# A change to a kernel

A Trainium2 kernel in Tile for eight cores. Each change is traced through the code before it is run; then its result is given, and at the end why.

## The inputs

From the reference program:

~~~python
D_MODEL = 2048
BATCH = 1
SEQ = 512
DEPTH = 1
DEC_BATCH = 1
DEC_SEQ = 1024
PAST_LEN = 128
HEAD_DIM = 64
N_HEADS_A = 16
N_KV_HEADS_A = 4
GROUP_A = N_HEADS_A // N_KV_HEADS_A
WINDOW = 128
BLOCK = 128
N_HEADS_B = 8
D_A = N_HEADS_A * HEAD_DIM
D_KV_A = N_KV_HEADS_A * HEAD_DIM
D_B = N_HEADS_B * 2 * HEAD_DIM
D_MIX = D_A + D_B
SPLIT_WIDTHS = [D_A, D_KV_A, D_KV_A, D_A, D_B, D_B, D_B, D_B]
D_IN_PROJ = sum(SPLIT_WIDTHS)
SPLIT_POINTS = [int(c) for c in np.cumsum(SPLIT_WIDTHS)[:-1]]
NUM_BUCKETS = 32
MAX_DISTANCE = 128
EPS = 1e-6
kernel_name = "hymba_swa_sink_diffattn_t5bias_encoder"
_drawn_inputs = setup_float32
def setup_float32(seed: int = 0) -> dict:
    key = jax.random.key(0)
    ks = jax.random.split(key, 13)
    f32 = jnp.float32
    return {
        "x_prompt": jax.random.normal(ks[0], (BATCH, SEQ, D_MODEL), f32),
        "x_sample": jax.random.normal(ks[1], (DEC_BATCH, DEC_SEQ, D_MODEL), f32),
        "norm_g": 1.0 + 0.05 * jax.random.normal(ks[2], (DEPTH, D_MODEL), f32),
        "w_in": jax.random.normal(ks[3], (DEPTH, D_MODEL, D_IN_PROJ), f32) * D_MODEL ** -0.5,
        "w_out": jax.random.normal(ks[4], (DEPTH, D_MIX, D_MODEL), f32) * D_MIX ** -0.5,
        "sink": 0.5 * jax.random.normal(ks[5], (DEPTH, N_HEADS_A), f32),
        "lambda_q1": 0.1 * jax.random.normal(ks[6], (DEPTH, HEAD_DIM), f32),
        "lambda_k1": 0.1 * jax.random.normal(ks[7], (DEPTH, HEAD_DIM), f32),
        "lambda_q2": 0.1 * jax.random.normal(ks[8], (DEPTH, HEAD_DIM), f32),
        "lambda_k2": 0.1 * jax.random.normal(ks[9], (DEPTH, HEAD_DIM), f32),
        "subln_g": 1.0 + 0.05 * jax.random.normal(ks[10], (DEPTH, 2 * HEAD_DIM), f32),
        "rel_bias": 0.1 * jax.random.normal(ks[11], (NUM_BUCKETS, N_HEADS_A + N_HEADS_B), f32),
        "final_g": 1.0 + 0.05 * jax.random.normal(ks[12], (D_MODEL,), f32),
    }
def setup_float32(seed=0):
    import zlib
    import numpy as np
    out = dict(_drawn_inputs(seed))
    spreads = {}
    factors = {'sink': 8.0, 'lambda_q1': 6.483, 'lambda_k2': 8.0, 'subln_g': 3.083}
    for name, (base, spread) in spreads.items():
        noise = np.random.default_rng([zlib.crc32(name.encode()), seed]).standard_normal(out[name].shape)
        drawn = base * np.exp(spread * noise) if base else spread * noise
        out[name] = __import__('jax').numpy.asarray(drawn.astype(out[name].dtype))
    for name, factor in factors.items():
        out[name] = (out[name] * factor).astype(out[name].dtype)
    return out
def setup_inputs():
    return {k: jnp.asarray(v).astype(jnp.bfloat16) for k, v in setup_float32(0).items()}
~~~

## The kernel

This version passes the check below. Parts that the changes do not touch are left out, as marked.

~~~python
import numpy as np
import ml_dtypes
from concourse import bass, mybir
from concourse.libnrt import PhysicalAddress, get_dma_mask_from_physical, logical_to_physical_core_id
BF = mybir.dt.bfloat16
F32 = mybir.dt.float32
ACTF = mybir.ActivationFunctionType
OP = mybir.AluOpType
AX = mybir.AxisListType
GROUPS = [list(range(8))]
D = 2048
EPS = 1e-6
KB_ = 1024
L_MIN, L_MAX = 1e-20, 1e20
B_MIN, B_MAX = 2e-9, 5e8
def input_shard_spec():
    return {}
def _bucket(rel):
    n = abs(rel)
    if n < 8:
        b = n
    else:
        b = 15
        for lo, hi, v in ((8, 12, 8), (12, 16, 9), (16, 23, 10), (23, 32, 11), (32, 46, 12), (46, 64, 13), (64, 91, 14)):
            if lo <= n < hi:
                b = v
    return b + (16 if rel > 0 else 0)
# ... lines 28 to 45 left out
def kernel(tc, ins, outs):
# ... lines 47 to 59 left out
    u_dram = nc.dram_tensor("u_scratch", [3, 512], BF)
    u2_dram = nc.dram_tensor("u2_scratch", [3, 512], BF)
# ... lines 62 to 69 left out
    ):
        def mtile(shape, dt, name, off):
            return mp.tile(shape, dt, name=name, offset=off)
# ... lines 73 to 77 left out
        kvg = [mtile([128, 8, 4, 64], BF, "kvg0", 100 * KB_), mtile([128, 8, 4, 64], BF, "kvg1", 104 * KB_),
               kp.tile([128, 8, 4, 64], BF, name="kvg2")]
        WO_OFF = [0, 4, 8, 12, 116, 120, 124, 16, 20, 24, 28, 48, 52, 56, 32, 36]
# ... lines 81 to 84 left out
        def load_x(b):
            rows = bass.ds(pidS * 64, 64)
            x2_first[:] = [nc.sync.dma_start(out=xown[b][:], in_=xsrc[b][rows, :].rearrange("r (h c) -> (r h) c", h=2))]
        load_x(0)
        ident = kp.tile([128, 128], BF, name="ident")
        nc.scalar.dma_start(out=ident[:], in_=c_id[:, :])
        grow = kp.tile([16, 128], BF, name="grow")
        nc.sync.dma_start(out=grow[:], in_=ins["norm_g"][0].rearrange("(k p) -> k p", p=128))
        w_k = w_in.rearrange("(k p) c -> p k c", p=128)
        def load_w(k0, k1, q=nc.sync):
            sl = slice(k0, k1)
            o = []
            pid = pidS if q is nc.sync else pidA
            own = lambda c0: bass.ds(pid * 128 + c0, 128)
            kv = bass.ds((pid // 2) * 64 + (pid % 2) * 256 + 1024, 64)
            for dst, src in ((Wt[:, sl, 0:128], own(2560)), (Wt[:, sl, 128:256], own(3584)), (Wt[:, sl, 256:384], own(0)),
                             (Wg[:, sl, 0:128], own(1536)), (Wg[:, sl, 128:256], own(4608)), (Wg[:, sl, 256:384], own(5632)),
                             (Wg[:, sl, 384:448], kv)):
                o.append(q.dma_start(out=dst, in_=w_k[:, sl, src]))
            return o
        load_w(0, 4)
        w_after = load_w(8, 12)
        oh = mtile([32, 512], BF, "oh", 76 * KB_)
        nc.sync.dma_start(out=oh[:], in_=c_oh[:, :])
        mask = mtile([3, 512], F32, "mask", 77 * KB_)
        nc.sync.dma_start(out=mask[:], in_=c_mask[:, :])
        anti = kp.tile([128, 128], BF, name="anti")
        nc.sync.dma_start(out=anti[:], in_=c_anti[:, :])
        rb = kp.tile([32, 3], BF, name="rb")
        nc.sync.dma_start(out=rb[:, 0:2], in_=ins["rel_bias"][:, bass.ds(pidS * 2, 2)])
        nc.sync.dma_start(out=rb[:, 2:3], in_=ins["rel_bias"][:, bass.ds(pidS + 16, 1)])
        load_w(4, 6)
        load_x(1)
        load_w(6, 8)
        load_w(12, 14)
        bcon = kp.tile([128, 4], BF, name="bcon")
        lam4 = kp.tile([128, 4, 64], BF, name="lam4")
        subr = kp.tile([128, 128], BF, name="subr")
        pair = kp.tile([128, 128], F32, name="pair")
        def small_consts():
            first = nc.sync.dma_start(out=bcon[:, 0:1], in_=ins["rel_bias"][15:16, bass.ds(pidS + 16, 1)].partition_broadcast(128))
            nc.sync.dma_start(out=bcon[:, 1:2], in_=ins["rel_bias"][31:32, bass.ds(pidS + 16, 1)].partition_broadcast(128))
            nc.sync.dma_start(out=bcon[:, 2:4], in_=ins["sink"][0:1, bass.ds(pidS * 2, 2)].partition_broadcast(128))
            nc.sync.dma_start(out=subr[:], in_=ins["subln_g"][0:1, :].partition_broadcast(128))
            for i, n in enumerate(("lambda_q1", "lambda_k1", "lambda_q2", "lambda_k2")):
                nc.sync.dma_start(out=lam4[:, i, :], in_=ins[n][0:1, :].partition_broadcast(128))
            nc.sync.dma_start(out=pair[:], in_=c_pair[:, :])
            return first
        wz = mtile([128, 512], BF, "wz", 120 * KB_)
        nc.vector.memset(wz[:], 0.0)
        warm = kp.tile([128, 8], F32, name="warm")
        nc.vector.memset(warm[:, bass.ds((pidV // 2) * 2, 1)], 0.0)
        neghalf = kp.tile([128, 1], F32, name="neghalf")
        nc.vector.memset(neghalf[:], -0.5)
        obs = [kp.tile([128, 129], F32, name=f"ob{i}") for i in range(3)]
        for i in range(3):
            nc.vector.memset(obs[i][:, 128:129], (128 * EPS) ** 0.5)
        def warm_up(n, nm):
            dz = ps.tile([128, 512], F32, name=f"dz{nm}", tag="pv")
            for _ in range(n):
                nc.tensor.matmul(dz[:], lhsT=wz[:, 0:128], rhs=wz[:], start=True, stop=True)
        warm_up(7, 0)
        gT = kp.tile([128, 8, 2], F32, name="gT")
        pg = ps.tile([128, 16], BF, name="pg", tag="tp")
# ... lines 149 to 152 left out
        mas = [kp.tile([128, 8, 2, 32], BF, name=f"ma{u}") for u in range(6)]
        cm1 = tc.collective(replica_groups=GROUPS, shared_outs=[t[:] for t in xT] + [t[:] for t in mas[:3]] + [t[:] for t in kvg], sems=14)
        cc1 = cm1.__enter__()
        def hold(inst, until, why):
            tc.add_manual_dep(inst, until.name, mybir.DependencyInfo(mybir.DependencyClass.Sync, mybir.DependencyReason.DATA), reason=why)
        DG, SS = {}, {}
        def prep_stats(b):
            x2 = xown[b]
            junk = mtile([128, 512], BF, f"junkA{b}", 124 * KB_)
            junk2 = mtile([128, 512], BF, f"junkB{b}", 126 * KB_)
            ss = SS[b] = wk.tile([128, 2], F32, name=f"ss{b}", tag="ssx")
            nc.scalar.activation(junk[:], x2[:, 512:1024], ACTF.Square, scale=D ** -0.5, accum_out=ss[:, 0:1])
            nc.vector.tensor_tensor_reduce(out=junk2[:], in0=x2[:, 0:512], in1=x2[:, 0:512], scale=1.0 / D, scalar=0.0,
                                           op0=OP.mult, op1=OP.add, accum_out=ss[:, 1:2])
            if b == 0:
                nc.vector.tensor_copy(gT[:].rearrange("p k h -> p h k"), pg[:].rearrange("p (h k) -> p h k", h=2))
        def prep_rr(b):
            pss = ps.tile([128, 2], F32, name=f"pss{b}", tag="st" if b == 0 else "tp", bufs=2 if b == 0 else 1)
            nc.tensor.matmul(pss[:], lhsT=halves[:].rearrange("p a c -> p (a c)"), rhs=SS[b][:], start=True, stop=True)
            ms = wk.tile([128, 1], F32, name=f"ms{b}", tag="msx")
            nc.vector.tensor_scalar(ms[:], pss[:, 0:1], pss[:, 1:2], EPS, OP.add, OP.add)
            rr = wk.tile([128, 1], F32, name=f"rr{b}", tag="rrx")
            nc.gpsimd.tensor_tensor(rr[:], ms[:], neghalf[:], OP.pow)
            dg = wk.tile([128, 256], BF, name=f"dg{b}", tag="mx")
            nc.vector.tensor_scalar(dg[:, 0:128], ident[:], rr[:], None, OP.mult)
            DG[b] = dg
        def prep_tr(b, qs=(0, 1)):
            x2 = xown[b]
            for q in qs:
                pt = ps.tile([128, 4, 128], F32, name=f"pt{b}{q}", tag="st" if b == 0 else "tp", bufs=2 if b == 0 else 1)
                for k in range(4):
                    kk = 4 * q + k
                    nc.tensor.matmul(pt[:, k, :], lhsT=x2[:, kk * 128:kk * 128 + 128], rhs=DG[b][:, 0:128], start=True, stop=True)
                cuts = (0, 1, 2, 4) if b == 0 and q == 0 else (0, 4)
                for k0, k1 in zip(cuts, cuts[1:]):
                    kk, st_ = 4 * q + k0, k1 - k0
                    ev = nc.vector.tensor_tensor(mine[b][:, kk:kk + st_, :].rearrange("p k (r h) -> p k r h", h=2),
                                                 pt[:, k0:k0 + st_, :].rearrange("p k (r h) -> p k r h", h=2),
                                                 gT[:, kk:kk + st_, :].unsqueeze(2).broadcast_to([128, st_, 64, 2]), OP.mult)
                if b == 0 and q == 1:
                    hold(w_after[0].ins, ev.ins, "weights behind the first gather")
                if b == 2:
                    gather(b, ((4 * q, 4 * q + 4, 2 * b + 1 + q),))
        def gather(b, pieces, after=None):
            incs = []
            for lo, hi, q in pieces:
                inc = 0
                for kk in range(lo, hi):
                    inc += cc1.remote_dma_broadcast_einops(xT[b][:, kk, :, :], mine[b][:, kk, :], remote_sem=cc1.sems[q],
                                                           repeat="R p f -> S p R f")
                    if after is not None:
                        hold(cc1.triggers[-1].ins, after.ins, "second half behind the weights")
                incs.append(inc)
            for (lo, hi, q), inc in zip(pieces, incs):
                cc1.wait_inc(cc1.sems[q], inc, acquire=[xT[b][:, lo:hi, :, :]])
        prep_stats(0)
        prep_rr(0)
# ... lines 210 to 213 left out
        E = kp.tile([128, 3, 384], BF, name="E")
        Hk = kp.tile([128, 3, 384], BF, name="Hk")
        ok3 = kp.tile([3, 1], F32, name="ok3")
        okp = kp.tile([128, 1], F32, name="okp")
        allok = kp.tile([128, 8, 1], F32, name="allok")
        flag = kp.tile([1, 1], mybir.dt.int32, name="flag")
        lall = kp.tile([128, 12, 4], F32, name="lall")
        ones = kp.tile([128, 1], F32, name="ones")
        def in_range(out, v, lo, hi, nm, a=None):
            p, f = v.shape[0], v.free_size()
            if a is None:
                a = wk.tile([p, f], F32, name=f"ra{nm}", tag=f"ra{nm}", bufs=1)
            nc.vector.tensor_scalar(a[:], v, lo, None, OP.is_ge)
            nc.vector.scalar_tensor_tensor(a[:], v, hi, a[:], OP.is_le, OP.mult)
            nc.vector.tensor_reduce(out, a[:], AX.X, OP.min)
        def u_table():
            pu = ps.tile([3, 512], F32, name="pu", tag="tp")
            nc.tensor.matmul(pu[:], lhsT=rb[:], rhs=oh[:], start=True, stop=True)
            uf = mtile([3, 512], F32, "uf", 79 * KB_)
            nc.scalar.activation(uf[:], pu[:], ACTF.Exp)
            in_range(ok3[:], uf[:], B_MIN, B_MAX, "u", mtile([3, 512], F32, "rau", 82 * KB_))
            ub = mtile([3, 512], BF, "ub", 81 * KB_)
            nc.vector.tensor_tensor(ub[:], uf[:], mask[:], OP.mult)
            nc.gpsimd.dma_start(out=u_dram[:, :], in_=ub[:])
        def hk_load():
            for h in range(3):
                base = u_dram[h:h + 1, 0:384]
                src = bass.AP(tensor=base.tensor, offset=base.offset, ap=[[1, 128], [1, 384]])
                nc.gpsimd.dma_start(out=Hk[:, h, :], in_=src)
        def e_table(h):
            if True:
                pe = ps.tile([128, 384], F32, name=f"pe{h}", tag="tp")
                nc.tensor.matmul(pe[:], lhsT=anti[:], rhs=Hk[:, h, :], start=True, stop=True)
                nc.vector.tensor_copy(E[:, h, :], pe[:])
        SEQ = [(0, 1024), (1024, 512)]
        qA = kp.tile([128, 1536], BF, name="qA")
        qB = kp.tile([128, 1536], BF, name="qB")
        kB = kp.tile([128, 1536], BF, name="kB")
        kA = kp.tile([128, 1536], BF, name="kA")
        vv = kp.tile([128, 12, 194], BF, name="vv")
        g2 = kp.tile([128, 12, 256], BF, name="g2")
        nc.gpsimd.memset(vv[:, :, 64:65], 1.0)
        nc.gpsimd.memset(vv[:, :, 193:194], 1.0)
        SLOT = {"qB": 0, "kB": 128, "qA": 256}
        QK = {"qA": qA, "qB": qB, "kB": kB}
        KORD = [0, 1, 2, 3, 8, 9, 10, 11, 4, 5, 6, 7, 12, 13, 14, 15]
        def mm_T(acc, b, nm, k):
            nc.tensor.matmul(acc, lhsT=Wt[:, k, SLOT[nm]:SLOT[nm] + 128], rhs=xT[b][:, k % 8, :, :].rearrange("p R f -> p (R f)")[:, k // 8::2], start=(k == KORD[0]), stop=(k == KORD[-1]))
        def mm_tok(acc, b, i, k, c0=0, c1=448):
            nc.tensor.matmul(acc, lhsT=xT[b][:, k % 8, 2 * i:2 * i + 2, :].rearrange("p R f -> p (R f)")[:, k // 8::2], rhs=Wg[:, k, c0:c1], start=(k == KORD[0]), stop=(k == KORD[-1]))
        def ev_T(acc, b, nm):
            nc.scalar.copy(QK[nm][:, b * 512:b * 512 + 512], acc)
        def ev_v(acc, t):
            nc.vector.tensor_copy(vv[:, t, 65:193], acc[:, 128:256])
        def ev_gate(t):
            nc.gpsimd.tensor_tensor(g2[:, t, 128:256], g2[:, t, 128:256], sub4[:], OP.mult)
        def ev_tok(acc, b, i, gate=True):
            t = b * 4 + i
            th = wk.tile([128, 2, 128], F32, name=f"th{t}", tag="th", bufs=2)
            gsrc = bass.AP(tensor=acc.tensor, offset=acc.offset, ap=[acc.ap[0], [256, 2], [1, 128]])
            nc.scalar.activation(th[:], gsrc, ACTF.Tanh, scale=0.5)
            nc.vector.scalar_tensor_tensor(g2[:, t, :].rearrange("p (s c) -> p s c", s=2), th[:], 1.0, gsrc, OP.add, OP.mult)
            if gate:
                ev_gate(t)
                ev_v(acc, t)
        def kv_send(b, srcs):
            kvm = wk.tile([128, 4, 64], BF, name=f"kvm{b}", tag="kvm", bufs=2)
            for dst, src in srcs:
                nc.vector.tensor_copy(kvm[:, dst, :], src)
            inc = cc1.remote_dma_broadcast_einops(kvg[b][:], kvm[:], remote_sem=cc1.sems[10 + b], repeat="R p t d -> S p R t d")
            cc1.wait_inc(cc1.sems[10 + b], inc, acquire=[kvg[b][:]])
        KD = {}
        def kv_recv(b):
            sl = (pidV // 2) * 2
            kd = wk.tile([128, 4, 2, 64], BF, name=f"kd{b}", tag="kd", bufs=1)
            nc.vector.tensor_copy(kd[:], kvg[b][:, bass.ds(sl, 1), :, :].rearrange("p r t d -> p (r t) d").unsqueeze(2).broadcast_to([128, 4, 2, 64]))
            nc.vector.tensor_copy(vv[:, 4 * b:4 * b + 4, 0:64], kvg[b][:, bass.ds(sl + 1, 1), :, :].rearrange("p r t d -> p (r t) d"))
            KD[b] = kd
        def tr_k(b):
            kd = KD[b]
            pk = ps.tile([128, 4, 128], BF, name=f"pk{b}", tag="tp")
            for i in range(4):
                nc.tensor.transpose(pk[:, i, :], kd[:, i, :, :].rearrange("p a d -> p (a d)"), ident[:])
            nc.vector.tensor_copy(kA[:, b * 512:b * 512 + 512], pk[:].rearrange("p t c -> p (t c)"))
        PB = {}
        PBOFF = [76, 80, 84, 88, 92, 96, 100, 112]
        def b_scores(s, kb, q0):
            t0, n = SEQ[s]
            nb = n // 128
            if q0 == 0:
                if s == 1:
                    PB[s, kb] = mtile([128, 2, 512], BF, f"PBp{kb}", (104 + 2 * kb) * KB_)
                else:
                    PB[s, kb] = mtile([128, 2, 1024], BF, f"PBs{kb}", PBOFF[kb] * KB_)
            pb = PB[s, kb]
            if True:
                st = ps.tile([128, 2, 512], F32, name=f"stB{s}{kb}{q0}", tag="st", bufs=2)
                for c in range(2):
                    nc.tensor.matmul(st[:, c, :], lhsT=kB[64 * c:64 * c + 64, t0 + kb * 128:t0 + kb * 128 + 128],
                                     rhs=qB[64 * c:64 * c + 64, t0 + q0:t0 + q0 + 512], start=True, stop=True)
                a, z = q0 // 128, q0 // 128 + 4
                segs = [(a, min(z, kb - 1), bconf[:, 1:2]), (max(a, kb - 1), min(z, kb + 2), None), (max(a, kb + 2), z, bconf[:, 0:1])]
                for lo, hi, bias in segs:
# ... lines 317 to 320 left out
                    if bias is None:
                        nc.scalar.activation(o, i_, ACTF.Exp, scale=0.125)
                        j0 = (lo - kb + 1) * 128
                        w = (hi - lo) * 128
                        nc.vector.tensor_tensor(o, o, E[:, 2:3, j0:j0 + w].broadcast_to([128, 2, w]), OP.mult)
                    else:
                        nc.scalar.activation(o, i_, ACTF.Exp, scale=0.125, bias=bias)
        PA = {}
        def a_scores(s, kb):
# ... lines 330 to 334 left out
            st = ps.tile([128, 2, 512], F32, name=f"stA{s}{kb}", tag="st", bufs=2)
            for h in range(2):
                nc.tensor.matmul(st[:, h, 0:w], lhsT=kA[64 * h:64 * h + 64, t0 + kb * 128:t0 + kb * 128 + 128],
                                 rhs=qA[64 * h:64 * h + 64, t0 + lo * 128:t0 + hi * 128], start=True, stop=True)
            pa = wk.tile([128, 2, 384], BF, name=f"PA{s}{kb}", tag="PA", bufs=8)
            PA[s, kb] = (pa, lo)
            nc.scalar.activation(pa[:, :, 0:w], st[:, :, 0:w], ACTF.Exp, scale=0.125)
            nc.vector.tensor_tensor(pa[:, :, 0:w], pa[:, :, 0:w], E[:, 0:2, j0:j0 + w], OP.mult)
        def new_mT(u):
            return wk.tile([128, 8, 2, 32], BF, name=f"mT{u}", tag="mT", bufs=3)
        MX = {}
        def pv_block(s, qb, tag="pv"):
            t0, n = SEQ[s]
            nb = n // 128
            t = t0 // 128 + qb
            nbuf = 1 if tag == "pv" else 2
            if tag == "st":
                pv = ps.tile([128, 2, 512], F32, name=f"pv{t}", tag=tag, bufs=2)[:, 0, :]
            else:
                pv = ps.tile([128, 512], F32, name=f"pv{t}", tag=tag, bufs=nbuf)
# ... lines 355 to 367 left out
        def pv_tail(t, pv):
            rc = wk.tile([128, 4], F32, name=f"rc{t}", tag="rc", bufs=4)
            nc.vector.reciprocal(rc[:], lall[:, t, :])
            nc.vector.tensor_tensor(rc[:], rc[:], mul4[:], OP.mult)
            t1 = wk.tile([128, 128], F32, name=f"t1{t}", tag="t1")
            nc.scalar.activation(t1[:], pv[:, 194:322], ACTF.Copy, scale=rc[:, 2:3])
            ob = obs[t % 3]
            nc.vector.scalar_tensor_tensor(ob[:, 0:128], pv[:, 323:451], rc[:, 3:4], t1[:], OP.mult, OP.add)
            mx = wk.tile([128, 256], BF, name=f"mx{t}", tag="mx")
            for h in range(2):
                nc.vector.scalar_tensor_tensor(mx[:, 64 * h:64 * h + 64], pv[:, 129 * h:129 * h + 64], rc[:, h:h + 1],
                                               g2[:, t, 64 * h:64 * h + 64], OP.mult, OP.mult)
            oj = wk.tile([128, 129], BF, name=f"oj{t}", tag="oj")
            sB = wk.tile([128, 1], F32, name=f"sB{t}", tag="sB", bufs=4)
            nc.scalar.activation(oj[:], ob[:], ACTF.Square, scale=128 ** -0.5, accum_out=sB[:])
            rB = wk.tile([128, 1], F32, name=f"rB{t}", tag="rB", bufs=4)
            nc.gpsimd.tensor_tensor(rB[:], sB[:], neghalf[:], OP.pow)
            MX[t] = (mx, ob, rB)
        def mix_b(t):
            mx, ob, rB = MX[t]
            nc.vector.scalar_tensor_tensor(mx[:, 128:256], ob[:, 0:128], rB[:], g2[:, t, 128:256], OP.mult, OP.mult)
        def tr_m(t, mT, mixed=False):
            if not mixed:
                mix_b(t)
            mx = MX[t][0]
            pm = ps.tile([128, 2, 128], BF, name=f"pm{t}", tag="tp")
            for a in range(2):
                nc.tensor.transpose(pm[:, a, :], mx[:, 128 * a:128 * a + 128], ident[:])
            qi = t % 2
            nc.vector.tensor_copy(mT[:, 4 * qi:4 * qi + 4, :, :].rearrange("p s a t -> p a s t"),
                                  pm[:].rearrange("p a (s t) -> p a s t", s=4))
        def a2a(u, mT):
            cc, sem = (cc1, 7 + u) if u < 3 and not CC2 else (CC2[-1], 6 + u)
            inc = cc.remote_dma_broadcast_einops(mas[u][:], mT[:], remote_sem=cc.sems[sem], rearrange="R p S a t -> S p R a t")
            cc.wait_inc(cc.sems[sem], inc, acquire=[mas[u][:]])
        CC2 = []
        accs = []
        accs.append(ps.tile([128, 512], F32, name="ip0", tag="mm", bufs=2))
        accs.append(ps.tile([128, 512], F32, name="ip1", tag="mm", bufs=2))
        s0 = ps.tile([128, 2, 512], F32, name="ip2", tag="st", bufs=2)
        s1 = ps.tile([128, 2, 512], F32, name="ip3", tag="st", bufs=2)
        a6 = ps.tile([128, 512], F32, name="ip6", tag="pv")
        views = [accs[0][:], accs[1][:], s0[:, 0, :], s0[:, 1, :], s1[:, 0, :], s1[:, 1, :], a6[:]]
        for j, k in enumerate(KORD):
            for i, nm in enumerate(("qB", "kB", "qA")):
                mm_T(views[i], 0, nm, k)
            for i in range(4):
                mm_tok(views[3 + i][:, 0:448], 0, i, k)
            if j == 4:
                u_table()
            if j == 0:
                gather(0, ((4, 8, 2),), w_after[4])
            if j == 7:
                prep_stats(1)
                w_last = load_w(14, 16, nc.scalar)
            if j == 8:
                prep_rr(1)
            if j == 9:
                prep_tr(1, (0,))
            if j == 10:
                prep_tr(1, (1,))
                gather(1, ((0, 4, 3), (4, 8, 4)), w_last[3])
                hold(small_consts().ins, cc1.triggers[-1].ins, "small loads behind the second gather")
                load_x(2)
                hk_load()
        fgb = kp.tile([128, 512], BF, name="fgb")
        xres = kp.tile([128, 6, 512], BF, name="xres")
        def out_consts():
            for j in range(4):
                hs = slice(32 * j, 32 * j + 32)
                cs = slice(512 * j, 512 * j + 512)
                nc.sync.dma_start(out=fgb[hs, :], in_=ins["final_g"][cs].unsqueeze(0).partition_broadcast(32))
                nc.sync.dma_start(out=xres[hs, 0:4, :], in_=xs.rearrange("(u t) c -> t u c", u=4)[bass.ds(pidS * 32, 32), :, cs])
                nc.sync.dma_start(out=xres[hs, 4:6, :], in_=xp.rearrange("(u t) c -> t u c", u=2)[bass.ds(pidS * 32, 32), :, cs])
        for i, nm in enumerate(("qB", "kB", "qA")):
            ev_T(views[i], 0, nm)
        kv_send(0, [(i, views[3 + i][:, 384:448]) for i in range(4)])
# ... lines 445 to 448 left out
        sub4 = kp.tile([128, 128], BF, name="sub4")
        bconf = kp.tile([128, 2], F32, name="bconf")
        es4 = kp.tile([128, 4], F32, name="es4")
        lj = kp.tile([128, 64], F32, name="lj")
        ls = kp.tile([128, 2], F32, name="ls")
        mul4 = kp.tile([128, 4], F32, name="mul4")
        out_consts()
        def consts_a():
            nc.vector.tensor_copy(bconf[:], bcon[:, 0:2])
            nc.vector.tensor_scalar(sub4[:], subr[:], 0.4, None, OP.mult)
            nc.vector.memset(es4[:], 0.0)
            nc.vector.memset(mul4[:, 0:2], 0.5)
            nc.vector.memset(mul4[:, 2:3], 1.0)
        def consts_b():
            for i in range(2):
                nc.vector.tensor_tensor_reduce(out=lj[:], in0=lam4[:, 2 * i, :], in1=lam4[:, 2 * i + 1, :], scale=1.0, scalar=0.0,
                                               op0=OP.mult, op1=OP.add, accum_out=ls[:, i:i + 1])
        def consts_c():
            nc.scalar.activation(es4[:, 0:2], bcon[:, 2:4], ACTF.Exp)
            nc.scalar.activation(ls[:], ls[:], ACTF.Exp)
        def consts_d():
            nc.vector.tensor_tensor(mul4[:, 3:4], ls[:, 1:2], ls[:, 0:1], OP.subtract)
            nc.vector.tensor_scalar(mul4[:, 3:4], mul4[:, 3:4], -0.2, None, OP.add)
        w_ok = w_out.rearrange("(k p) c -> p k c", p=128)
        WO = {}
        def load_wo(lo, hi):
            t = mtile([128, hi - lo, 2048], BF, f"wo{lo}", WO_OFF[lo] * KB_)
            nc.sync.dma_start(out=t[:], in_=w_ok[:, lo:hi, :])
            for kc in range(lo, hi):
                WO[kc] = t[:, kc - lo, :]
        KVB = {}
        def groups(b):
            out = []
            def eighth(box, mk, one, fin, q):
                def go():
                    if q == 0:
                        box.append(mk())
                    for k in KORD[2 * q:2 * q + 2]:
                        one(box[0][:], k)
                    if q == 7:
                        fin(box[0][:])
                return go
            for nm in ("kB", "qB", "qA"):
                box = []
                mk = lambda nm=nm: ps.tile([128, 512], F32, name=f"ac{nm}{b}", tag="mm", bufs=2)
                for q in range(8):
                    out.append((0.53, 0.48 * (q == 7), eighth(box, mk, lambda a, k, nm=nm: mm_T(a, b, nm, k), lambda a, nm=nm: ev_T(a, b, nm), q)))
                if nm == "kB":
                    for i in range(4):
                        def kv_quarter(i=i, box=KVB.setdefault(b, [])):
                            if i == 0:
                                box.append(ps.tile([128, 4, 64], F32, name=f"akv{b}", tag="mm", bufs=2))
                            for k in KORD:
                                mm_tok(box[0][:, i, :], b, i, k, 384, 448)
                            if i == 3:
                                kv_send(b, [(slice(0, 4), box[0][:])])
                        out.append((0.53, 0.0, kv_quarter))
            for i in range(4):
                box = []
                mk = lambda i=i: ps.tile([128, 512], F32, name=f"at{b}{i}", tag="mm", bufs=2)
# ... lines 509 to 511 left out
        def run(groups_, fills):
            for i, g in enumerate(groups_):
                g()
                for f in fills.get(i, ()):
                    f()
        def plan(groups_, units, events, t_act):
            EV_ACT = {"ps": 1.1, "c": 0.2}
            t, free, todo = 0.0, [t_act, t_act], list(units)
            done = {}
            def more(limit, need=2):
                nonlocal t, t_act
                while todo and "E2" in done:
                    ready = [u for u in todo if u[0] in done and done[u[0]] + u[1] <= t][:2]
                    if len(ready) < min(need, len(todo)) or max(free) > limit:
                        return
                    t = max(t, max(free)) + 0.22
                    for b, u in enumerate(ready):
                        todo.remove(u)
                        u[4]()
# ... lines 531 to 533 left out
            done[None] = 0.0
            for i, (pe, act, g) in enumerate(groups_):
                g()
                t += pe
# ... lines 538 to 548 left out
        B = lambda s, kb, q0=0: (lambda: b_scores(s, kb, q0))
        A = lambda s, kb: (lambda: a_scores(s, kb))
        TK = lambda b: (lambda: tr_k(b))
        KR = lambda b: (lambda: kv_recv(b))
        def half(gs):
            cuts = [(0, 4), (4, 8), (8, 10), (10, 12)] + [(i, i + 4) for i in range(12, len(gs), 4)]
            return [lambda lo=lo, hi=hi: [g[2]() for g in gs[lo:hi]] for lo, hi in cuts]
        ucost = lambda s, kb, q0: 0.95 + 0.2 * ((q0 // 128 < kb - 1) + (q0 // 128 + 4 > kb + 2))
# ... lines 557 to 561 left out
        W_ = lambda lo, hi: ("w", lambda: load_wo(lo, hi))
        ET = lambda h: (f"E{h}", lambda: e_table(h))
# ... lines 564 to 584 left out
        PV = lambda s, qb, tag="pv": (lambda: pv_block(s, qb, tag))
        TM = lambda t, mT: (lambda: tr_m(t, mT))
        def SEND(b, mT):
            return lambda: a2a(b, mT)
# ... lines 589 to 607 left out
        YOFF = [40, 60, 68, 76, 84, 92]
        YA = [mtile([128, 8, 512], BF, f"yall{u}", YOFF[u] * KB_) for u in range(6)]
        PY = {}
        FAST = 4
        def op_part(u, lo, hi):
            if lo == 0:
                PY[u] = ps.tile([128, 512], F32, name=f"py{u}", tag="mm", bufs=2)
            py, ma = PY[u], mas[u]
            if lo == 0 and u >= FAST:
                for j in range(4):
                    nc.tensor.matmul(py[32 * j:32 * j + 32, :], lhsT=ident[:, 32 * j:32 * j + 32], rhs=xres[:, u, :],
                                     start=True, stop=False, tile_position=(0, 32 * j))
            for kc in range(lo, hi):
                a, r = kc // 8, kc % 8
                for j in range(4):
                    nc.tensor.matmul(py[32 * j:32 * j + 32, :], lhsT=ma[:, r, a, :], rhs=WO[kc][:, j * 512:j * 512 + 512],
                                     start=(kc == 0 and u < FAST), stop=(kc == 15), tile_position=(0, 32 * j))
        FIN = {}
        def op_fin(u):
            py = PY[u]
            z = wk.tile([128, 512], F32, name=f"z{u}", tag="z")
            zj = wk.tile([128, 512], BF, name=f"zj{u}", tag="zj")
            zs = wk.tile([128, 1], F32, name=f"zs{u}", tag="zs")
            if u < FAST:
                nc.vector.tensor_tensor(z[:], py[:], xres[:, u, :], OP.add)
            nc.scalar.activation(zj[:], z[:] if u < FAST else py[:], ACTF.Square, accum_out=zs[:])
            FIN[u] = (z, zs)
        ZR = {}
        def op_out(u):
            z, zs = FIN[u]
            pz = ps.tile([128, 1], F32, name=f"pz{u}", tag="tp")
            nc.tensor.matmul(pz[:], lhsT=pair[:], rhs=zs[:], start=True, stop=True)
            zr = wk.tile([128, 1], F32, name=f"zr{u}", tag="zr")
            zm = wk.tile([128, 1], F32, name=f"zm{u}", tag="zm")
            nc.vector.tensor_scalar(zm[:], pz[:], EPS, None, OP.add)
            if u >= FAST:
                nc.vector.tensor_tensor(z[:], PY[u][:], fgb[:], OP.mult)
            nc.gpsimd.tensor_tensor(zr[:], zm[:], neghalf[:], OP.pow)
            ZR[u] = zr
        def op_send(u):
            z, zr = FIN[u][0], ZR[u]
            y = wk.tile([128, 512], BF, name=f"y{u}", tag="y")
            if u < FAST:
                nc.vector.scalar_tensor_tensor(y[:], z[:], zr[:], fgb[:], OP.mult, OP.mult)
            else:
                nc.vector.tensor_scalar(y[:, 0:352], z[:, 0:352], zr[:], None, OP.mult)
                nc.scalar.activation(y[:, 352:512], z[:, 352:512], ACTF.Copy, scale=zr[:])
            yall = YA[u]
            cc = CC2[-1]
            o = outs[1][0][u * 256:u * 256 + 256] if u < 4 else outs[0][0][(u - 4) * 256:(u - 4) * 256 + 256]
            if True:
                for arm in tc.SwitchCoreId([mybir.EngineType.Pool, mybir.EngineType.SP], n=256):
                    rank = arm.logical % 8
                    node = arm.node_id_4 & 1
                    first = arm.logical % 128 - rank
                    phys = [logical_to_physical_core_id(first + r, node, trn_type="TRN2") for r in range(8)]
                    to = PhysicalAddress.from_phys(phys[0])
                    cc.remote_dma(yall[:, rank, :], y[:], remote_sem=cc.sems[u], pid=to.pnc, routing_id=to.rid,
                                  dma_engine_mask=get_dma_mask_from_physical(phys[rank], phys[0]))
                    if rank == 0:
                        total = sum(bin(get_dma_mask_from_physical(p, phys[0])).count("1") for p in phys)
                        cc.wait_inc(cc.sems[u], total, acquire=[yall[:]])
                        for j in range(4):
                            nc.sync.dma_start(out=o.rearrange("(r t) c -> t r c", t=32)[:, :, j * 512:j * 512 + 512], in_=yall[32 * j:32 * j + 32, :, :])
        cm1.__exit__(None, None, None)
        cm2 = tc.collective(replica_groups=GROUPS, shared_outs=[t[:] for t in YA] + [t[:] for t in mas[3:]] + [allok[:]], sems=13)
        CC2.append(cm2.__enter__())
        man = tc.manual_schedule(engines={mybir.EngineType.PE, mybir.EngineType.Pool, mybir.EngineType.DVE, mybir.EngineType.Activation, mybir.EngineType.SP})
        man.__enter__()
        OP_ = lambda u, lo: (lambda: op_part(u, lo, lo + 2))
        FI = lambda u: (lambda: op_fin(u))
        OU = lambda u: (lambda: op_out(u))
        OS = lambda u: (lambda: op_send(u))
        def check_local():
            nc.vector.memset(ones[:], 1.0)
            in_range(okp[:], lall[:].rearrange("p t m -> p (t m)"), L_MIN, L_MAX, "l")
            nc.vector.tensor_tensor(okp[0:3, :], okp[0:3, :], ok3[:], OP.mult)
            inc = CC2[0].remote_dma_broadcast_einops(allok[:], okp[:], remote_sem=CC2[0].sems[12], repeat="R p f -> S p R f")
            CC2[0].wait_inc(CC2[0].sems[12], inc, acquire=[allok[:]])
        def check_all():
            oks = wk.tile([128, 1], F32, name="oks", tag="oks", bufs=1)
            nc.vector.tensor_reduce(oks[:], allok[:].rearrange("p r f -> p (r f)"), AX.X, OP.add)
            pf = ps.tile([1, 1], F32, name="pf", tag="tp")
            nc.tensor.matmul(pf[:], lhsT=oks[:], rhs=ones[:], start=True, stop=True)
            nc.vector.tensor_scalar(flag[:], pf[:], 1023.5, None, OP.is_lt)
        MB = lambda t: (lambda: mix_b(t))
        TP = lambda t, mT: (lambda: tr_m(t, mT, True))
        run([OP_(u, lo) for u in range(6) for lo in range(0, 16, 2)], {
            0: [TM(7, mTs[3]), SEND(3, mTs[3])],
            1: [PV(1, 0)],
# ... lines 698 to 724 left out
        man.__exit__(None, None, None)
        cm2.__exit__(None, None, None)
        unsafe = nc.values_load(flag[0:1, 0:1], min_val=0, max_val=1)
        with tc.If(unsafe != 0):
            ohr = mtile([32, 512], BF, "ohr", 100 * KB_)
            nc.sync.dma_start(out=ohr[:], in_=c_ohr[:, :])
            amask = mtile([3, 512], F32, "amask", 101 * KB_)
            nc.sync.dma_start(out=amask[:], in_=c_amask[:, :])
            pu = ps.tile([3, 512], F32, name="pu2", tag="tp")
            nc.tensor.matmul(pu[:], lhsT=rb[:], rhs=ohr[:], start=True, stop=True)
            ub = mtile([3, 512], BF, "ub2", 103 * KB_)
            nc.vector.tensor_tensor(ub[:], pu[:], amask[:], OP.add)
            nc.sync.dma_start(out=u2_dram[:, :], in_=ub[:])
            Hk2 = mtile([128, 3, 384], BF, "Hk2", 104 * KB_)
            Fb = mtile([128, 3, 384], F32, "Fb", 108 * KB_)
            for h in range(3):
                base = u2_dram[h:h + 1, 0:384]
                nc.sync.dma_start(out=Hk2[:, h, :], in_=bass.AP(tensor=base.tensor, offset=base.offset, ap=[[1, 128], [1, 384]]))
            for h in range(3):
                pe = ps.tile([128, 384], F32, name=f"pf{h}", tag="tp")
                nc.tensor.matmul(pe[:], lhsT=anti[:], rhs=Hk2[:, h, :], start=True, stop=True)
                nc.vector.tensor_copy(Fb[:, h, :], pe[:])
            sinkf = mtile([128, 2], F32, "sinkf", 113 * KB_)
# ... lines 748 to 751 left out
            def safe_block(s, qb):
                t0, n = SEQ[s]
                nb, t = n // 128, t0 // 128 + qb
                qs = slice(t0 + qb * 128, t0 + qb * 128 + 128)
                pv = ps.tile([128, 512], F32, name=f"spv{t}", tag="pv")
                for m in range(4):
                    is_a, i = m < 2, m % 2
                    rows = slice(64 * i, 64 * i + 64)
                    st = ps.tile([128, 2, 512], F32, name=f"sst{t}{m}", tag="st", bufs=2)
                    stf = st[:].rearrange("p a f -> p (a f)")
                    a, z = max(0, qb - 1), min(nb, qb + 2)
                    lo, hi = (a, z) if is_a else (0, nb)
                    q_, k_ = (qA, kA) if is_a else (qB, kB)
                    for f0 in range(lo * 128, hi * 128, 512):
                        f1 = min(f0 + 512, hi * 128)
                        nc.tensor.matmul(stf[:, f0 - lo * 128:f1 - lo * 128], lhsT=q_[rows, qs], rhs=k_[rows, t0 + f0:t0 + f1], start=True, stop=True)
                    w = (hi - lo) * 128
                    cs = lambda x, y: slice((x - lo) * 128, (y - lo) * 128)
                    nc.vector.scalar_tensor_tensor(sc[:, cs(a, z)], stf[:, cs(a, z)], 0.125,
                                                   Fb[:, i if is_a else 2, (a - qb + 1) * 128:(z - qb + 1) * 128], OP.mult, OP.add)
                    for x, y, col in ((lo, a, 0), (z, hi, 1)):
                        if x < y:
                            nc.vector.tensor_scalar(sc[:, cs(x, y)], stf[:, cs(x, y)], 0.125, bconf[:, col:col + 1], OP.mult, OP.add)
                    mx_ = wk.tile([128, 2], F32, name=f"smx{t}{m}", tag="smx")
                    nc.vector.tensor_reduce(mx_[:, 0:1], sc[:, 0:w], AX.X, OP.max)
                    if is_a:
                        nc.vector.tensor_tensor(mx_[:, 0:1], mx_[:, 0:1], sinkf[:, i:i + 1], OP.max)
                    nc.vector.tensor_scalar(mx_[:, 0:1], mx_[:, 0:1], -1.0, None, OP.mult)
                    nc.scalar.activation(pp[:, 0:w], sc[:, 0:w], ACTF.Exp, bias=mx_[:, 0:1], accum_out=lall[:, t, m:m + 1])
                    if is_a:
                        nc.scalar.activation(mx_[:, 1:2], sinkf[:, i:i + 1], ACTF.Exp, bias=mx_[:, 0:1])
                        nc.vector.tensor_tensor(lall[:, t, m:m + 1], lall[:, t, m:m + 1], mx_[:, 1:2], OP.add)
                    for kb in range(lo, hi):
                        pt = ps.tile([128, 128], BF, name=f"spt{t}{m}{kb}", tag="tp")
                        nc.tensor.transpose(pt[:], pp[:, cs(kb, kb + 1)], ident[:])
                        nc.vector.tensor_copy(ppT[:, kb - lo, :], pt[:])
                    vs = slice(0, 65) if is_a else slice(65, 194)
                    off = 129 * i + (0 if is_a else 194)
                    for kb in range(lo, hi):
                        nc.tensor.matmul(pv[:, off:off + vs.stop - vs.start], lhsT=ppT[:, kb - lo, :], rhs=vv[:, t0 // 128 + kb, vs],
                                         start=(kb == lo), stop=(kb == hi - 1))
                pv_tail(t, pv)
            cm3 = tc.collective(replica_groups=GROUPS, shared_outs=[x[:] for x in YA] + [x[:] for x in mas], sems=12)
            CC2.append(cm3.__enter__())
            for u in range(6):
                mT = new_mT(10 + u)
                for qi in range(2):
                    t = 2 * u + qi
                    safe_block(0 if t < 8 else 1, t % 8)
                    tr_m(t, mT)
                a2a(u, mT)
            for u in range(6):
                op_part(u, 0, 16)
                op_fin(u)
                op_out(u)
                op_send(u)
            cm3.__exit__(None, None, None)
~~~

## The check

Each version is built for the chip and then run in the instruction-level simulator with its race detector on. The run must end, and the outputs must be finite and agree with the reference within bounds. A version can fail by a data race, a semaphore race, a deadlock, NaN or inf, wrong values, a read of memory that it has not written, or a refusal by the build. The simulator fills memory that was never written with NaN and refuses most reads of bytes that still belong to an earlier tile. Tile gives a tile its slot at its first write; tiles of one tag take their slots in the order in which the code first writes them, while other ready work may be reordered; a deadlock over slots is found when the kernel is built.

## Change 1, to the kernel above

~~~diff
--- before.py
+++ after.py
@@ -397,7 +397,7 @@
             nc.vector.tensor_copy(mT[:, 4 * qi:4 * qi + 4, :, :].rearrange("p s a t -> p a s t"),
                                   pm[:].rearrange("p a (s t) -> p a s t", s=4))
         def a2a(u, mT):
-            cc, sem = (cc1, 7 + u) if u < 3 and not CC2 else (CC2[-1], 6 + u)
+            cc, sem = (cc1, 7 + u) if u < 3 and not CC2 else (CC2[-1], 6 + u if len(CC2) < 2 else (7, 8, 9, 10, 11, 14)[u])
             inc = cc.remote_dma_broadcast_einops(mas[u][:], mT[:], remote_sem=cc.sems[sem], rearrange="R p S a t -> S p R a t")
             cc.wait_inc(cc.sems[sem], inc, acquire=[mas[u][:]])
         CC2 = []
@@ -646,31 +646,51 @@
             ZR[u] = zr
         def op_send(u):
             z, zr = FIN[u][0], ZR[u]
-            y = wk.tile([128, 512], BF, name=f"y{u}", tag="y")
+            yall = YA[u]
+            y = yall[:, 0, :]
             if u < FAST:
-                nc.vector.scalar_tensor_tensor(y[:], z[:], zr[:], fgb[:], OP.mult, OP.mult)
+                nc.vector.scalar_tensor_tensor(y, z[:], zr[:], fgb[:], OP.mult, OP.mult)
             else:
                 nc.vector.tensor_scalar(y[:, 0:352], z[:, 0:352], zr[:], None, OP.mult)
                 nc.scalar.activation(y[:, 352:512], z[:, 352:512], ACTF.Copy, scale=zr[:])
-            yall = YA[u]
             cc = CC2[-1]
+            parts = [slice(0, 8, 2), slice(1, 8, 2)] if u > 3 else [slice(0, 8)]
+            sems = [cc.sems[u]] + [cc.sems[8 + u]] * (u > 3)
+            PART[u] = parts
+            engines = [mybir.EngineType.Pool, mybir.EngineType.SP] + [mybir.EngineType.Activation] * (u == 5)
+            for arm in tc.SwitchCoreId(engines, n=256):
+                rank = arm.logical % 8
+                node = arm.node_id_4 & 1
+                first = arm.logical % 128 - rank
+                phys = [logical_to_physical_core_id(first + r, node, trn_type="TRN2") for r in range(8)]
+                to = PhysicalAddress.from_phys(phys[0])
+                masks = [get_dma_mask_from_physical(p, phys[0]) for p in phys]
+                counts = [bin(m).count("1") * (r > 0) for r, m in enumerate(masks)]
+                if rank:
+                    cc.remote_dma(yall[:, rank, :], y, remote_sem=sems[rank % len(parts)], pid=to.pnc, routing_id=to.rid,
+                                  dma_engine_mask=masks[rank], local_sem=cc.sems[6])
+                    if u == 5:
+                        cc.wait_inc(cc.sems[6], 6 * counts[rank], acquire_for_writing=[t[:, 0, :] for t in YA], block_collective=True)
+                else:
+                    for sem, p in zip(sems, parts):
+                        cc.wait_inc(sem, sum(counts[p]), acquire=[yall[:, p, :]])
+                    if u < 3:
+                        op_store(u, 0, nc.sync, range(4))
+                    if u == 5:
+                        op_store(3, 0, nc.sync, range(4))
+                        op_store(4, 0, nc.sync, range(4))
+                        op_store(4, 1, nc.sync, range(4))
+                        op_store(5, 0, nc.scalar, range(4))
+                        op_store(5, 1, nc.sync, range(3))
+                        op_store(5, 1, nc.scalar, range(3, 4))
+        PART = {}
+        def op_store(u, i, q, js):
             o = outs[1][0][u * 256:u * 256 + 256] if u < 4 else outs[0][0][(u - 4) * 256:(u - 4) * 256 + 256]
-            if True:
-                for arm in tc.SwitchCoreId([mybir.EngineType.Pool, mybir.EngineType.SP], n=256):
-                    rank = arm.logical % 8
-                    node = arm.node_id_4 & 1
-                    first = arm.logical % 128 - rank
-                    phys = [logical_to_physical_core_id(first + r, node, trn_type="TRN2") for r in range(8)]
-                    to = PhysicalAddress.from_phys(phys[0])
-                    cc.remote_dma(yall[:, rank, :], y[:], remote_sem=cc.sems[u], pid=to.pnc, routing_id=to.rid,
-                                  dma_engine_mask=get_dma_mask_from_physical(phys[rank], phys[0]))
-                    if rank == 0:
-                        total = sum(bin(get_dma_mask_from_physical(p, phys[0])).count("1") for p in phys)
-                        cc.wait_inc(cc.sems[u], total, acquire=[yall[:]])
-                        for j in range(4):
-                            nc.sync.dma_start(out=o.rearrange("(r t) c -> t r c", t=32)[:, :, j * 512:j * 512 + 512], in_=yall[32 * j:32 * j + 32, :, :])
+            p = PART[u][i]
+            for j in js:
+                q.dma_start(out=o.rearrange("(r t) c -> t r c", t=32)[:, p, j * 512:j * 512 + 512], in_=YA[u][32 * j:32 * j + 32, p, :])
         cm1.__exit__(None, None, None)
-        cm2 = tc.collective(replica_groups=GROUPS, shared_outs=[t[:] for t in YA] + [t[:] for t in mas[3:]] + [allok[:]], sems=13)
+        cm2 = tc.collective(replica_groups=GROUPS, shared_outs=[t[:] for t in YA] + [t[:] for t in mas[3:]] + [allok[:]], sems=14)
         CC2.append(cm2.__enter__())
         man = tc.manual_schedule(engines={mybir.EngineType.PE, mybir.EngineType.Pool, mybir.EngineType.DVE, mybir.EngineType.Activation, mybir.EngineType.SP})
         man.__enter__()
@@ -791,7 +811,7 @@
                         nc.tensor.matmul(pv[:, off:off + vs.stop - vs.start], lhsT=ppT[:, kb - lo, :], rhs=vv[:, t0 // 128 + kb, vs],
                                          start=(kb == lo), stop=(kb == hi - 1))
                 pv_tail(t, pv)
-            cm3 = tc.collective(replica_groups=GROUPS, shared_outs=[x[:] for x in YA] + [x[:] for x in mas], sems=12)
+            cm3 = tc.collective(replica_groups=GROUPS, shared_outs=[x[:] for x in YA] + [x[:] for x in mas], sems=15)
             CC2.append(cm3.__enter__())
             for u in range(6):
                 mT = new_mT(10 + u)
~~~

### Trace

1. Hunks, in order.
 - `a2a`: the semaphore index becomes `6 + u if len(CC2) < 2 else (7, 8, 9, 10, 11, 14)[u]`. It changes cm3 semaphores only; in cm2 the index stays `6 + u`.
 - `op_send`: tag `y` of `wk` goes; `y = yall[:, 0, :]`. Sends run only for `if rank:`, with `local_sem=cc.sems[6]`. For u > 3 the ranks split into even and odd, on `sems[u]` and `sems[8 + u]`.
 - `op_send`, end: for u = 5 a wait on `sems[6]` on ranks 1 to 7; the stores of u = 3, 4, 5 on rank 0 move there. Activation joins that switch.
 - `op_store` and `PART` are new; stores use `p = PART[u][i]`.
 - cm2: `sems=13` to 14. cm3: `sems=12` to 15.

2. `a2a` expression. It parses as `(CC2[-1], (6 + u if len(CC2) < 2 else (...)[u]))`. Main path, u = 0..2 before cm2: `CC2` is empty and the first arm gives cc1 sems 7, 8, 9. For u = 3, 4, 5, `len(CC2)` is 1 and the indices are 9, 10, 11. In the recovery path `len(CC2)` is 2 and u = 0..5 gives 7, 8, 9, 10, 11, 14. All are below 15. This closes.

3. `y` in the shared tile. `yall` is [128, 8, 512] BF, so `yall[:, 0, :]` is [128, 512] at 1 KiB per partition, step 1 in the last dim. For u < 4 VectorE writes it whole; for u = 4, 5 VectorE writes columns 0:352 and ScalarE 352:512. SBUF is legal for both. Does a peer write the same bytes? Peers send to `pid=to.pnc` of `phys[0]`, into `yall[:, rank, :]` with rank 1 to 7. On rank 0 slot 0 is therefore written locally only. On ranks 1 to 7 nobody writes any slot remotely. No overlap.

4. Is slot 0 on rank 0 written before the stores? `op_store` reads `YA[u][32 * j:32 * j + 32, p, :]`; for u = 3, p is `slice(0, 8)`, and for u = 4, i = 0, p is 0, 2, 4, 6. Slot 0 comes from the local VectorE and ScalarE writes into the same tile, which Tile orders before the read. Slots 1 to 7 come under `acquire=[yall[:, p, :]]`.

5. Counts on rank 0. `counts = [bin(m).count("1") * (r > 0) ...]` zeroes r = 0, which sends nothing. For u < 4, `sum(counts[slice(0, 8)])` covers ranks 1 to 7, all on `sems[0]` since `rank % 1` is 0. For u = 4, 5: rank 1 goes to `sems[1]` and part `slice(1, 8, 2)` holds 1, 3, 5, 7; rank 2 goes to `sems[0]` and part 0 holds 0, 2, 4, 6. Senders and sums match.

6. Source reuse. Each non-zero rank sends six times, each adding `counts[rank]` to its own `sems[6]`; at u = 5 it waits for `6 * counts[rank]`. The total equals what six sends give, so no partial sum can meet it. `a2a` in cm2 uses 9 to 11 and in cm3 avoids 6, so nothing else counts there. Before the wait nothing rewrites slot 0 of any YA tile, since each u has its own tile.

7. Stores. u = 0, 1, 2 are stored at their own call. At u = 5: (3,0), (4,0), (4,1), (5,0), and (5,1) as j 0..2 on SP plus j 3 on ACT. Every output row block is written once. `range(3)` and `range(3, 4)` make up the four column blocks. `PART[3]`, `PART[4]` are set by the earlier calls. `op_store` is defined before the first call of `op_send` on either path. The ACT queue may issue DMAs and is in the engine list for u = 5 only, where it is used.

8. Semaphore indices in cm2, listed in full.
 - Y gathers, even or whole: `cc.sems[u]`, 0 to 5.
 - Local completion: 6.
 - `a2a` u = 3, 4, 5: 9, 10, 11.
 - Y gathers, odd part: `[cc.sems[8 + u]] * (u > 3)`, so 12 for u = 4 and 13 for u = 5.
 - `check_local`: `remote_sem=CC2[0].sems[12]` and `CC2[0].wait_inc(CC2[0].sems[12], inc, acquire=[allok[:]])`; the diff does not alter it.
 `cc = CC2[-1]` in the main path is `CC2[0]`. So is semaphore 12 shared between the `allok` broadcast and the odd half of the u = 4 gather? Yes; indices 7 and 8 stay unused.

9. Is the sharing harmless through ordering? On rank 0 semaphore 12 receives the `allok` increments of all eight cores and the u = 4 increments of ranks 1, 3, 5, 7. Two waits stand on it: one for `allok` and one for `sum(counts[1::2])` acquiring `yall[:, 1::2, :]`. A count does not tell which sender added. For example, rank 1's Y data can land while rank 2's `okp` has not; the `allok` threshold is then reached by the wrong increments. Conversely, if the Y wait is reckoned first, `okp` increments can meet it before the Y data lands.

10. Does any dependency force all `okp` arrivals on rank 0 before any u = 4 send? A u = 4 send needs the a2a for `mas[4]`, that is mixes of blocks t = 8, 9 from all cores. `okp` needs `lall` of all twelve blocks, t = 10 and 11 too. A send of `mT` for u = 4 therefore needs nothing of `okp`. A local wait for `allok` on rank 1 shows that broadcasts landed on rank 1, not on rank 0. The Trainium skill's "DMA: Bandwidth & Descriptors" states that nothing orders DMAs across the 16 engines, and that two DMAs in flight on one semaphore let a wait pass before the first has fully landed. The same arithmetic applies here with different senders. The position of `check_local` in the `run` table is left out, but on the sender's side program order would still not order completion of one core's broadcast against another core's send.

11. Is an index check or a build refusal met earlier? `sems=14` covers index 13, and cm3's 15 covers 14. The printed code gives no rule against one semaphore in two calls. In cm3, sems 0..5, 6, 7..11, 12, 13, 14 are distinct, and `check_local` belongs to `CC2[0]`, so the recovery path has no collision.

12. Could the counts hang? The increments add to the sum of both waits, so all arrive at the end; a missed count is not the trouble. The flag could be computed early on unlanded `allok`, but the detector meets the ambiguous wait first.

13. Weighing. Slot 0 as source, rank 0 stores, split counts and cm3 indices close. The unresolved fault is `sems[8 + u]` at u = 4 equal to `sems[12]` of `check_local`, with two independent kinds of remote increments on rank 0 and no order between them and the waits. The forecast is a semaphore race on semaphore 12 of the second collective.

Verdict before the run: it fails with a semaphore race (chance of passing: 8 in 100).

### Result

The version failed with a semaphore race.

~~~text
concourse.bass_interp.WorkerRaceCondition: Worker process crashed during simulation: 1 (exit code 1)
Worker 1 raised bass_rust.SemaphoreRace: core 1 (I-3599) increments semaphore 113:collective_12_88 from 32 to 48 and is ordered neither after DVE (I-35166)'s wait for it >= 32 nor after core 0 (I-2727) (incremented it to 18), core 1 (I-2727) (incremented it to 20), core 7 (I-2727) (incremented it to 22), core 6 (I-2727) (incremented it to 24), core 5 (I-2727) (incremented it to 26), core 2 (I-2727) (incremented it to 28), core 4 (I-2727) (incremented it to 30), core 3 (I-2727) (incremented it to 32), which that wait counted: on hardware it may land first and be what that wait saw instead.
~~~

## Trying a fix

Step 8 found it. `collective_12_88` is slot 12: the eight I-2727 increments, 16 to 32, are the `okp` broadcast that DVE's `allok` wait counts. I-3599's 16 belong to the odd half of u = 4, by core 1's send.

~~~diff
--- before.py
+++ after.py
@@ -703,6 +703,6 @@
             in_range(okp[:], lall[:].rearrange("p t m -> p (t m)"), L_MIN, L_MAX, "l")
             nc.vector.tensor_tensor(okp[0:3, :], okp[0:3, :], ok3[:], OP.mult)
-            inc = CC2[0].remote_dma_broadcast_einops(allok[:], okp[:], remote_sem=CC2[0].sems[12], repeat="R p f -> S p R f")
-            CC2[0].wait_inc(CC2[0].sems[12], inc, acquire=[allok[:]])
+            inc = CC2[0].remote_dma_broadcast_einops(allok[:], okp[:], remote_sem=CC2[0].sems[7], repeat="R p f -> S p R f")
+            CC2[0].wait_inc(CC2[0].sems[7], inc, acquire=[allok[:]])
         def check_all():
             oks = wk.tile([128, 1], F32, name="oks", tag="oks", bufs=1)
~~~

Slot 7 has no other user in the second collective, so the `allok` wait can count only `okp` increments, and slot 12 serves only the odd half of u = 4. No count grows, and the third collective is untouched. The first collective used index 7 for `mas[0]`, but index 9 is already reused that way in the passing kernel. A fault in the new source wait on slot 6 or in the delayed stores may still be hidden. Chance of passing: 77 in 100.

The patched version passed the check.

The run confirms that giving `allok` index 7 of the second collective removes the race and that no second fault stands behind it in the check; it was not run on a chip. The patch cures the fault: it adds no order and gives up nothing of the change. It does not explain the first 16 of the count. No other printed place needs mending.

## Why change 1 failed

The deciding rule is the message's own: an increment that a wait for at least a count did not count must be ordered after that wait, or after the increments which that wait counted. Before the change the Y sends used only `cc.sems[u]`, 0 to 5, so `allok` had index 12 to itself in the second collective.

On a chip harm is possible (not run). A u = 4 send comes behind its own core's wait for `allok`, but that wait shows only that the `okp` broadcasts landed on that core, not on rank 0. `allok` could therefore be read before it lands, and `flag` be wrong. The Trainium skill's DMA page reports stale reads on trn2 when in-flight DMAs share a semaphore.

The trace in hindsight. The forecast was right. Step 8 decided it by listing the indices of the second collective and finding 12 twice; steps 9 and 10 gave the missing order.

The result settles step 9's open direction: the reported wait is the one that counts `okp`. Step 9's example, rank 1's Y data, fits the report. Step 10 lacked the left-out place of `check_local` in the `run` table; the message shows that nothing orders the pair. The second direction, Y data read early on `okp` counts, was conditional and was not reported. The patched version passed with the odd half left on 12, so sharing the index was the fault.

To carry over. When a change adds semaphore indices by formula to a collective, list every index that collective uses, fixed ones such as `sems[12]` in untouched helpers included, and check that where two streams share one, the increments that a wait does not count are ordered after that wait or after the increments that it counts.
